# A transformer trunk mixing window attention, retention and gated MLP branches

A Trainium2 kernel in raw Bass, and a series of changes to it. Each change is traced through the code, then its result is given.

The kernel runs `depth` layers over 512 tokens, held as four tiles of 128 rows. Weight strips pass through three `raw` slots and three `w_hi`/`w_lo` slots, and PE forms each product with a weight strip from three matmuls (`mm3`) into eight PSUM banks. PE, ACT, Pool and DVE each walk the same list from `plan_schedule(depth)` and act on the entries that concern them. For the group `bv`, ACT copies the bank to SBUF, DVE sums each head, Pool centres and scales the tile in place, and PE then uses it in `ret_o`. All order between engines comes from named semaphores, most of whose wait counts are computed from layer, tile and schedule position.

## The inputs

The reference program's inputs, by name, type and shape:

~~~text
x: float32 [1, 512, 1024]
p: float32 [2, 1, 512, 256]
norm_mix_pre: float32 [2, 1024]
w_in: float32 [2, 1024, 2688]
gmlp_ln_w: float32 [2, 256]
gmlp_ln_b: float32 [2, 256]
gmlp_ws: float32 [2, 4, 128, 128]
gmlp_bs: float32 [2, 4, 128]
ret_gn_w: float32 [2, 384]
attn_sinks: float32 [2, 6]
w_out: float32 [2, 1024, 1024]
norm_mix_post: float32 [2, 1024]
norm_ffn_pre: float32 [2, 1024]
w_ffn_in: float32 [2, 1024, 5632]
w_ffn_out: float32 [2, 2816, 1024]
norm_ffn_post: float32 [2, 1024]
w_ple_gate: float32 [2, 1024, 1024]
w_ple_proj: float32 [2, 256, 1024]
ple_norm: float32 [2, 1024]
~~~

## The kernel

This version passes the check below. Parts that the changes do not touch are left out, as marked.

~~~python
import numpy as np
import concourse.bass as bass
from concourse import mybir
F32 = mybir.dt.float32
F32R = mybir.dt.float32r
BF16 = mybir.dt.bfloat16
I32 = mybir.dt.int32
ALU = mybir.AluOpType
ACT = mybir.ActivationFunctionType
AX = mybir.AxisListType
P = 128
D = 1024
S = 512
TILES = S // P
KD = D // P
HD = 64
A_HEADS = 4
B_HEADS = 6
C_HEADS = 6
BW = B_HEADS * HD
AW = A_HEADS * HD
FF = 2816
FCH = FF // P
PLE = 256
EPS = 1e-6
NEG = -1e30
SLOTS = 3
RAWS = 3
PIECE = 1024
GROUPS = {
# ... lines 31 to 38 left out
GNAMES = list(GROUPS)
def plan_strips():
    strips = []
    for g, (_, width) in GROUPS.items():
        n = 1 if width == 256 else 2
        strips += [("in", g, i) for i in range(n)]
    strips += [("out", None, i) for i in (3, 2, 1, 0)]
    strips += [("ffn", None, j) for j in range(FCH)]
    strips += [("fo", None, i) for i in range(FCH // 2)]
    strips += [("ple", None, 0)]
    strips += [("gate", None, i) for i in range(4)]
    return strips
STRIPS = plan_strips()
NS = len(STRIPS)
SIDX = {s: i for i, s in enumerate(STRIPS)}
def plan_mixers():
    at = {}
    def put(u, *e):
        at.setdefault(u, []).append(e)
# ... lines 58 to 70 left out
    return at
def plan_schedule(depth):
    ev = []
    strips = {kind: [s for s in STRIPS if s[0] == kind] for kind, _, _ in STRIPS}
# ... lines 75 to 77 left out
    def add(*e, lay=None):
        ev.append((layer if lay is None else lay, e))
    def mm(strip, m, lay=None):
        add("mm", strip, m, lay=lay)
    def close(strip):
        add("conv", SIDX[strip] + SLOTS)
    def tail(pair, renew, after):
# ... lines 85 to 202 left out
ACT_EVAC = ["ckv", "cq", "bv", "a", "bg"]
DVE_EVAC = ["bk", "bq"]
POSTS = ["mix", "ffn", "ple"]
TSTAGES = ["mix", "ffn", "gate"]
# ... lines 207 to 209 left out
    def angles(half, theta):
        inv = (1.0 / (f(theta) ** (np.arange(half, dtype=f) / f(half)))).astype(f)
        a = (pos[:, None] * inv[None, :]).astype(f).reshape(TILES, P, half).transpose(1, 0, 2)
        return np.cos(a).astype(f).reshape(P, -1), np.sin(a).astype(f).reshape(P, -1)
# ... lines 214 to 225 left out
TABLE_COLS = {}
# ... lines 227 to 231 left out
TABLE_W = _at
def build_trunk(nc, depth, x_in, p_t, pre_mix, w_in, ln_w, ln_b, ws_t, bs_t, gn_w, sinks, w_out,
                post_mix, pre_ffn, w_ffn_in, w_ffn_out, post_ffn, w_gate, w_ple, ple_norm,
                table, later, out):
    KB = 1024
    BASE = (nc.sbuf_base + 31) // 32 * 32
    def place(name, shape, dt, kb):
        return nc.alloc_sbuf_tensor_at(name, shape, dt, offset=BASE + int(kb * KB))
# ... lines 240 to 294 left out
    def T_(name):
        a, b = TABLE_COLS[name]
        return tab[:, a:b]
    tiny_at = [0]
    def small(n):
        a = tiny_at[0]
        tiny_at[0] += n
        return tiny[:, a:a + n]
# ... lines 303 to 328 left out
    banks = [nc.alloc_psum_tensor(f"bank{i}", [P, 512], F32) for i in range(8)]
    sems = {}
    def sem(name):
        sems[name] = nc.alloc_semaphore(name)
        return sems[name]
# ... lines 334 to 347 left out
    lo_ready = sem("lo_ready")
    mm_done = sem("mm_done")
    x_T = sem("x_T")
    h_hi_ready = sem("h_hi_ready")
    h_lo_ready = sem("h_lo_ready")
    post_sq = sem("post_sq")
    post_r = sem("post_r")
    x_new = sem("x_new")
    ple_ready = sem("ple_ready")
    pre_sq = sem("pre_sq")
    pre_r = sem("pre_r")
    xn_ready = sem("xn_ready")
    evac_act = sem("evac_act")
    evac_dve = sem("evac_dve")
    ck_roped = sem("ck_roped")
    cq_roped = sem("cq_roped")
    b_roped = sem("b_roped")
    v_summed = sem("v_summed")
    v_ready = sem("v_ready")
    state_zero = sem("state_zero")
    swa_T = sem("swa_T")
    swa_cT = sem("swa_cT")
    swa_cur = sem("swa_cur")
    swa_S = sem("swa_S")
    swa_prev = sem("swa_prev")
    swa_m = sem("swa_m")
    swa_exp = sem("swa_exp")
    swa_PT = sem("swa_PT")
    swa_PTm = sem("swa_PTm")
    swa_o = sem("swa_o")
    swa_yr = sem("swa_yr")
    ret_T = sem("ret_T")
    ret_kqT = sem("ret_kqT")
    ret_sc = sem("ret_sc")
    ret_scm = sem("ret_scm")
    ret_o = sem("ret_o")
    ret_kv = sem("ret_kv")
    ret_state = sem("ret_state")
    ret_oread = sem("ret_oread")
    ret_v = sem("ret_v")
    ret_r = sem("ret_r")
    ret_yr = sem("ret_yr")
    y_T = sem("y_T")
    y_hi_ready = sem("y_hi_ready")
    y_lo_ready = sem("y_lo_ready")
    ws_ready = sem("ws_ready")
    gm_v = sem("gm_v")
    gm_r = sem("gm_r")
    gm_vn = sem("gm_vn")
    gm_mix = sem("gm_mix")
    gm_ya = sem("gm_ya")
    silu_ready = sem("silu_ready")
    prod_ready = sem("prod_ready")
    mid_hi_ready = sem("mid_hi_ready")
    mid_lo_ready = sem("mid_lo_ready")
    p_hi_ready = sem("p_hi_ready")
    p_lo_ready = sem("p_lo_ready")
    sig_ready = sem("sig_ready")
    pool_step = sem("pool_step")
    pool_init = sem("pool_init")
    dve_step = sem("dve_step")
    schedule = plan_schedule(depth)
    order_mm = {(layer, *e[1:]): i for i, (layer, e) in enumerate(
        [entry for entry in schedule if entry[1][0] == "mm"])}
    last_use = {layer * NS + SIDX[strip]: i for (layer, strip, _), i in order_mm.items()}
    order_yT = []
    for layer, e in schedule:
        if e[0] in ("swa_yT", "ret_yT", "gmlp_yT"):
            order_yT += [(layer, e)] * (2 if e[0] == "gmlp_yT" else 1)
    def y_count(layer, e):
        return len(order_yT) - order_yT[::-1].index((layer, e))
    order_T = [(layer, *e[1:]) for layer, e in schedule if e[0] == "T"]
    def t_count(layer, stage, m, half=1):
        return 2 * order_T.index((layer, stage, m)) + half + 1
    order_post = [(layer, *e[1:]) for layer, e in schedule if e[0] == "post"]
    def post_count(layer, stage, m):
        return order_post.index((layer, stage, m)) + 1
    def post_used(n):
        layer, stage, m = order_post[n - 1]
        if stage == "ple":
            return ple_ready, layer * TILES + m + 1
        return x_new, x_count(layer, stage, m)
    def x_count(layer, stage, m):
        return layer * 3 * TILES + TSTAGES.index(stage) * TILES + m + 1
    def pre_count(layer, stage, m):
        return layer * 2 * TILES + (TILES if stage == "ffn" else 0) + m + 1
    def xn_count(layer, m):
        return layer * TILES + m + 1
    def mm_count(layer, strip, m):
        return order_mm[(layer, strip, m)] + 1
    def used_count(g):
        return last_use[g] + 1
    def group_final(gname):
        n = 1 if GROUPS[gname][1] == 256 else 2
        return ("in", gname, n - 1)
    def evac(layer, gname, m):
        if gname in ACT_EVAC:
            return evac_act, layer * 4 * len(ACT_EVAC) + 4 * ACT_EVAC.index(gname) + m + 1
        return evac_dve, layer * 4 * len(DVE_EVAC) + 4 * DVE_EVAC.index(gname) + m + 1
    def pieces(g):
        layer, (kind, name, i) = g // NS, STRIPS[g % NS]
        def view(w, k0, kn, c0, cn):
            return w[layer, k0 * P:(k0 + kn) * P, c0:c0 + cn].rearrange("(k p) c -> p k c", p=P)
        if kind == "in":
            c0, width = GROUPS[name]
            kn = KD // (1 if width == 256 else 2)
            return [view(w_in, i * kn + j * kn // 2, kn // 2, c0, width) for j in range(2)]
        if kind == "ffn":
            return [view(w_ffn_in, 0, KD, j * FF + i * P, P) for j in range(2)]
        w = {"out": w_out, "fo": w_ffn_out, "gate": w_gate, "ple": w_ple}[kind]
        return [view(w, 2 * i + j, 1, 0, D) for j in range(2)]
    def piece_size(g):
        kind, name, _ = STRIPS[g % NS]
        return GROUPS[name][1] * (4 if GROUPS[name][1] == 256 else 2) if kind == "in" else PIECE
    def in_parts(g, j):
        kind, name, i = STRIPS[g % NS]
        n = piece_size(g)
        if kind == "out" and 2 <= 2 * i + j < 5:
            return [(slice(0, n), gn_col[:, 2 * i + j - 2:2 * i + j - 1])]
        if kind != "in":
            return [(slice(0, n), None)]
        width = GROUPS[name][1]
        kn = n // width
        k0 = (i * 2 + j) * kn
        return [(slice(k * width, (k + 1) * width), mix_col[:, k0 + k:k0 + k + 1]) for k in range(kn)]
    def swa_bank(c, g):
        return banks[4 + 2 * (c % 2) + g]
    def ret_y_bank(c):
        return banks[7] if c < TILES - 1 else banks[5]
    with nc.Block() as block:
        @block.sync
        def _(sp):
            def load_x(m):
                sp.dma_start(x[:, m, :], x_in[m * P:(m + 1) * P, :]).then_inc(x_loaded[m], 16)
            sp.dma_start(tab[:, 0:P], table[:, 0:P]).then_inc(ident_loaded, 16)
            load_x(0)
            sp.dma_start(mix_col[:], pre_mix[0]).then_inc(mix_col_loaded, 16)
            for g in range(depth * NS):
                layer, s = divmod(g, NS)
                if s == 3:
                    if layer:
                        sp.wait_ge(mm_done, used_count((layer - 1) * NS + SIDX[("gate", None, 0)]))
                        sp.wait_ge(x_new, x_count(layer - 1, "ffn", 3))
                    sp.dma_start(wsT[:], ws_t[layer]).then_inc(ws_loaded, 16)
                    sp.dma_start(bs, bs_t[layer]).then_inc(params_loaded, 16)
                    sp.dma_start(snk, sinks[layer:layer + 1, :].partition_broadcast(P)).then_inc(params_loaded, 16)
                    sp.dma_start(gn_col[:], gn_w[layer]).then_inc(params_loaded, 16)
                    sp.dma_start(lnw[:], ln_w[layer:layer + 1, :].partition_broadcast(P)).then_inc(params_loaded, 16)
                    sp.dma_start(lnb[:], ln_b[layer:layer + 1, :].partition_broadcast(P)).then_inc(params_loaded, 16)
                if s == SIDX[("ffn", None, 0)]:
                    sp.wait_ge(ret_o, (layer + 1) * TILES)
# ... lines 499 to 503 left out
                if s == SIDX[("ple", None, 0)]:
                    sp.wait_ge(mm_done, used_count(layer * NS + SIDX[("fo", None, 5)]))
                    sp.dma_start(ple_w[:], ple_norm[layer:layer + 1, :].partition_broadcast(P)).then_inc(ple_w_loaded, 16)
                    if layer + 1 < depth:
# ... lines 508 to 523 left out
            for m in range(TILES):
                sp.wait_ge(x_new, x_count(depth - 1, "gate", m))
                sp.dma_start(out[m * P:(m + 1) * P, :], x[:, m, :]).then_inc(stored, 16)
            sp.wait_ge(stored, 16 * TILES)
        @block.tensor
        def _(pe):
            def mm3(out_ap, a_hi, a_lo, b_hi, b_lo, start, stop):
                pe.matmul(out_ap, a_hi, b_hi, start=start, stop=False, skip_group_check=True)
                pe.matmul(out_ap, a_hi, b_lo, start=False, stop=False, skip_group_check=True)
                return pe.matmul(out_ap, a_lo, b_hi, start=False, stop=stop, skip_group_check=True)
            def ts(m):
                return slice(m * P, (m + 1) * P)
            def mm_in(layer, g, strip, m):
                _, name, i = strip
                width = GROUPS[name][1]
                n = 1 if width == 256 else 2
                kn = KD // n
                if i == 0:
                    gi = GNAMES.index(name)
                    if gi:
                        pe.wait_ge(*evac(layer, GNAMES[gi - 1], m))
                    else:
                        pe.wait_ge(h_lo_ready, t_count(layer, "mix", m))
                hi = w_hi[g % SLOTS][:, 0:kn * width].rearrange("p (k c) -> p k c", k=kn)
                lo = w_lo[g % SLOTS][:, 0:kn * width].rearrange("p (k c) -> p k c", k=kn)
                for k in range(kn):
                    if k % (kn // 2) == 0:
                        pe.wait_ge(lo_ready, 2 * g + 1 + k // (kn // 2))
                    kk = i * kn + k
                    last = mm3(banks[m][:, 0:width], h_hi[:, kk, ts(m)], h_lo[:, kk, ts(m)],
                               hi[:, k, :], lo[:, k, :], kk == 0, kk == KD - 1)
                return last
            def mm_rows(a_hi, a_lo, k0, g, m, first, final):
                for k in range(2):
                    for half in range(2):
                        c = slice(k * D + half * 512, k * D + half * 512 + 512)
                        last = mm3(banks[2 * m + half][:, :], a_hi[:, k0 + k, ts(m)], a_lo[:, k0 + k, ts(m)],
                                   w_hi[g % SLOTS][:, c], w_lo[g % SLOTS][:, c],
                                   first and k == 0, final and k == 1)
                return last
            def mm_ffn(layer, g, strip, m):
                j = strip[2]
                cols = slice(0, S) if m is None else slice(m * S // 2, (m + 1) * S // 2)
                for part in range(2):
                    for k in range(KD):
                        c = slice(part * PIECE + k * P, part * PIECE + (k + 1) * P)
                        last = mm3(banks[2 * (j % 4) + part][:, cols], w_hi[g % SLOTS][:, c],
                                   w_lo[g % SLOTS][:, c], h_hi[:, k, cols], h_lo[:, k, cols],
                                   k == 0, k == KD - 1)
                return last
            def block_of(layer, strip, m):
                g = layer * NS + SIDX[strip]
                kind, _, i = strip
# ... lines 577 to 580 left out
                elif kind == "out":
                    if i == 3:
                        if m < 2:
                            pe.wait_ge(*evac(layer, GNAMES[-1], 2 * m + 1))
                        if m == 2:
                            pe.wait_ge(y_lo_ready, y_count(layer, ("ret_yT", 3)))
# ... lines 587 to 610 left out
                else:
                    if i == 0:
                        pe.wait_ge(ple_ready, layer * TILES + m + 1)
                    last = mm_rows(h_hi, h_lo, 2 * i, g, m, i == 0, i == 3)
                last.then_inc(mm_done, 1)
            def transposes(layer, stage, m):
                src = x[:, m, :]
# ... lines 618 to 633 left out
            def rows(g):
                return slice(HD * g, HD * (g + 1))
            pe.wait_ge(ident_loaded, 16)
            for layer, e in schedule:
# ... lines 638 to 707 left out
                            last = pe.transpose(banks[4 + i][:, j * P:(j + 1) * P],
                                                src[:, c, j * P:(j + 1) * P], T_("ident"))
                    last.then_inc(ret_T, 1)
                elif kind == "ret_sc":
                    c = e[1]
                    pe.wait_ge(ret_kqT, layer * TILES + c + 1)
                    for j in range(3):
                        for g in range(2):
                            last = pe.matmul(banks[4 + g][:, j * P:(j + 1) * P], kqT[rows(g), 0, j, :],
                                             kqT[rows(g), 1, j, :], start=True, stop=True,
                                             skip_group_check=True)
                    last.then_inc(ret_sc, 1)
                elif kind == "ret_o":
                    c = e[1]
                    pe.wait_ge(ret_scm, layer * TILES + c + 1)
                    pe.wait_ge(v_ready, layer * TILES + c + 1)
                    if c:
                        pe.wait_ge(ret_state, layer * 3 + c)
                    for j in range(3):
                        if c:
                            pe.matmul(banks[4][:, j * P:(j + 1) * P], kqT[:, 1, j, :], state[:, j, :],
                                      start=True, stop=False, skip_group_check=True)
                        for g in range(2):
                            cols = slice(j * P + g * HD, j * P + (g + 1) * HD)
                            last = pe.matmul(banks[4][:, cols], scm[:, g, j, :], bv[:, c, cols],
                                             start=(c == 0), stop=True, skip_group_check=True)
                    last.then_inc(ret_o, 1)
                    if c < TILES - 1:
                        for j in range(3):
                            last = pe.matmul(banks[5][:, j * P:(j + 1) * P], bk[:, c, j * P:(j + 1) * P],
                                             bv[:, c, j * P:(j + 1) * P], start=True, stop=True,
                                             skip_group_check=True)
                        last.then_inc(ret_kv, 1)
# ... lines 741 to 769 left out
        def _(act):
            def y_split(layer, e, bank, dst):
                n = y_count(layer, e)
                act.wait_ge(y_T, n)
                act.activation(dst, bank, ACT.Copy).then_inc(y_hi_ready, 1)
            def conv(g):
                if g >= depth * NS:
                    return
                n = piece_size(g)
                if g >= SLOTS:
                    act.wait_ge(mm_done, used_count(g - SLOTS))
                for j in range(2):
                    q = 2 * g + j
                    act.wait_ge(raw_loaded[q % RAWS], 16 * (q // RAWS + 1))
                    if j == 0 and g % NS == 0:
                        act.wait_ge(mix_col_loaded, 16 * (g // NS + 1))
                    if j == 0 and STRIPS[g % NS] == ("out", None, 2):
                        act.wait_ge(params_loaded, 16 * 5 * (g // NS + 1))
                    for cols, col in in_parts(g, j):
                        last = act.activation(w_hi[g % SLOTS][:, j * n + cols.start:j * n + cols.stop],
                                              raw[q % RAWS][:, cols], ACT.Copy,
                                              scale=1.0 if col is None else col)
                    last.then_inc(hi_ready, 1)
            squares = [0, 0]
            def after_squares():
                if squares[0]:
                    act.wait_ge(pre_sq, squares[0])
                if squares[1]:
                    act.wait_ge(post_sq, squares[1])
            def pre(layer, stage, m):
                n = pre_count(layer, stage, m)
                if layer == 0 and stage == "mix":
                    act.wait_ge(x_loaded[m], 16)
                elif stage == "mix":
# ... lines 804 to 809 left out
                squares[0] += 1
                act.activation(junk[:], x[:, m, :], ACT.Square, scale=D ** -0.5,
                               accum_out=ss_pre[n % 2]).then_inc(pre_sq, 1)
            def split_T(layer, stage, m):
                for half in range(2):
                    dst = h_hi[:, 4 * half:4 * half + 4, m * P:(m + 1) * P]
                    act.wait_ge(x_T, t_count(layer, stage, m, half))
                    src = banks[2 * m + half][:, :].rearrange("p (k t) -> p k t", k=4)
                    act.activation(dst, src, ACT.Copy).then_inc(h_hi_ready, 1)
            for layer, e in schedule:
                kind = e[0]
# ... lines 821 to 824 left out
                elif kind == "post":
                    _, stage, m = e
                    n = post_count(layer, stage, m)
                    strip = {"mix": ("out", None, 0), "ffn": ("fo", None, FCH // 2 - 1),
                             "ple": ("ple", None, 0)}[stage]
                    act.wait_ge(mm_done, mm_count(layer, strip, m))
                    if n > 2:
                        act.wait_ge(post_r, n - 2)
# ... lines 833 to 838 left out
                    if stage == "ffn" and m == 0:
                        act.wait_ge(p_loaded, 16 * (layer + 1))
                        act.activation(p_hi[:], p_raw[:], ACT.Copy).then_inc(p_hi_ready, 1)
                elif kind == "pre":
                    pre(layer, e[1], e[2])
                elif kind == "gated":
                    m = e[1]
                    act.wait_ge(mm_done, mm_count(layer, ("gate", None, 3), m))
                    if m or layer:
                        act.wait_ge(x_new, x_count(layer, "gate", m) - 1)
                    act.activation(sig[:, 0:512], banks[2 * m][:, :], ACT.Sigmoid)
                    act.activation(sig[:, 512:D], banks[2 * m + 1][:, :], ACT.Sigmoid).then_inc(sig_ready, 1)
                elif kind == "mid":
                    j = e[1]
                    act.wait_ge(mm_done, mm_count(layer, ("ffn", None, j), 1 if j < 3 else None))
                    if j or layer:
                        act.wait_ge(prod_ready, layer * FCH + j)
# ... lines 856 to 859 left out
                    act.activation(mid_hi[:, j, :], banks[2 * (j % 4) + 1][:, :],
                                   ACT.Copy).then_inc(mid_hi_ready, 1)
                elif kind == "swa_T":
                    c = e[1]
                    act.wait_ge(swa_T, layer * TILES + c + 1)
                    act.activation(cT[:, :, c * P:(c + 1) * P],
                                   banks[4][:, :].rearrange("p (k t) -> p k t", k=4),
                                   ACT.Copy).then_inc(swa_cT, 1)
                elif kind == "swa_cur":
                    c = e[1]
# ... lines 870 to 908 left out
                elif kind == "gmlp_yT":
                    n = y_count(layer, e)
                    for k in range(2):
                        act.wait_ge(y_T, n - 1 + k)
                        act.activation(y_hi[:, k, :], banks[6 + k][:, :], ACT.Copy).then_inc(y_hi_ready, 1)
                elif kind == "mm" and e[1][0] == "in":
                    _, strip, m = e
                    name = strip[1]
                    if strip != group_final(name) or name not in ACT_EVAC:
                        continue
                    act.wait_ge(mm_done, mm_count(layer, strip, m))
                    if name == "ckv":
                        act.wait_ge(pre_r, pre_count(layer, "mix", m))
                        act.activation(ck[:, m, :], banks[m][:, 0:P], ACT.Copy, scale=r_mix[m])
                        act.activation(cv[:, m, :], banks[m][:, P:2 * P], ACT.Copy, scale=r_mix[m]).then_inc(evac_act, 1)
                    elif name == "cq":
                        if m >= 2:
                            act.wait_ge(swa_T, layer * TILES + m - 1)
                        act.activation(cq[m % 2][:].rearrange("p (j g d) -> p g j d", j=3, g=2),
                                       banks[m][:, 0:BW].rearrange("p (g j d) -> p g j d", j=3, g=2),
                                       ACT.Copy, scale=r_mix[m]).then_inc(evac_act, 1)
                    elif name == "bv":
                        act.activation(bv[:, m, :], banks[m][:, 0:BW], ACT.Copy).then_inc(evac_act, 1)
                    elif name == "bg":
                        act.activation(bg[:, m, :], banks[m][:, 0:BW], ACT.Silu, scale=r_mix[m]).then_inc(evac_act, 1)
                    else:
                        if m == 0:
                            act.wait_ge(swa_prev, (layer + 1) * 3)
                        act.activation(uv[:, m, :], banks[m][:, :], ACT.Gelu_apprx_tanh,
                                       scale=r_mix[m]).then_inc(evac_act, 1)
        @block.gpsimd
        def _(pool):
            steps = [0]
            def step(ins):
                steps[0] += 1
                ins.then_inc(pool_step, 1)
                pool.wait_ge(pool_step, steps[0])
            pool.memset(half_neg, -0.5).then_inc(pool_init, 1)
            pool.memset(neg_big, NEG).then_inc(pool_init, 1)
            pool.wait_ge(pool_init, 2)
            def pre(layer, stage, m):
                n = pre_count(layer, stage, m)
                pool.wait_ge(pre_sq, n)
                if stage == "ffn" and xn_count(layer, m) > 2:
                    pool.wait_ge(xn_ready, xn_count(layer, m) - 2)
                if n > 1:
# ... lines 955 to 966 left out
            for layer, e in schedule:
                kind = e[0]
                if kind == "post":
# ... lines 970 to 973 left out
                    if n > 1:
                        pool.wait_ge(post_r, n - 1)
                    step(pool.tensor_scalar(t_post, ss_post[n % 2][:, 0:1], ss_post[n % 2][:, 1:2], EPS,
                                            ALU.add, ALU.add))
                    pool.tensor_tensor(r_post[n % 2], t_post, half_neg[:, 0:1], ALU.pow).then_inc(post_r, 1)
                elif kind == "pre":
                    pre(layer, e[1], e[2])
                elif kind == "swa_cur" and e[1] == 0:
                    if layer:
                        pool.wait_ge(x_new, x_count(layer - 1, "ffn", 3))
                    pool.memset(state[:], 0.0).then_inc(state_zero, 1)
                    pool.wait_ge(ws_loaded, 16 * (layer + 1))
                    pool.affine_select(out=wsT[:], in_=wsT[:], compare_op=ALU.is_ge, fill=0.0, base=0,
                                       pattern=[[0, A_HEADS], [1, P]],
                                       channel_multiplier=-1).then_inc(ws_ready, 1)
                elif kind == "mm" and e[1] == group_final("bv"):
                    m = e[2]
                    pool.wait_ge(v_summed, layer * TILES + m + 1)
                    v = bv[:, m, :].rearrange("p (h d) -> p h d", h=6)
                    step(pool.tensor_scalar(v_shift[m], v_sum[m], -1.0 / HD, None, ALU.mult))
                    pool.wait_ge(evac_act, evac(layer, "bv", m)[1])
                    step(pool.tensor_tensor(v, v, v_shift[m][:, :, None].to_broadcast([P, 6, HD]), ALU.add))
                    pool.tensor_tensor(v, v, s_v[m][:, :, None].to_broadcast([P, 6, HD]), ALU.mult).then_inc(v_ready, 1)
                elif kind == "ret_o":
                    c = e[1]
                    n = layer * TILES + c + 1
                    oc = ret_oc[:, c, :].rearrange("p (h d) -> p h d", h=6)
                    pool.wait_ge(ret_v, n)
                    if n > 1:
                        pool.wait_ge(ret_r, n - 1)
                    step(pool.tensor_tensor(rvt, rvar[c], s_o[c], ALU.mult))
                    step(pool.tensor_tensor(rvt, rvt, s_o[c], ALU.mult))
                    step(pool.tensor_scalar(rvt, rvt, 1.0 / HD, EPS, ALU.mult, ALU.add))
                    step(pool.tensor_tensor(rr, rvt, half_neg, ALU.pow))
                    step(pool.tensor_tensor(rr, rr, s_o[c], ALU.mult))
                    pool.tensor_tensor(oc, oc, rr[:, :, None].to_broadcast([P, 6, HD]), ALU.mult).then_inc(ret_r, 1)
                elif kind == "gmlp_v":
                    n = layer * TILES + e[1] + 1
# ... lines 1012 to 1014 left out
                    if n > 1:
                        pool.wait_ge(gm_r, n - 1)
                    step(pool.tensor_scalar(gvt, gvar, 1.0 / HD, EPS, ALU.mult, ALU.add))
                    pool.tensor_tensor(gr[e[1] % 2], gvt, half_neg[:, 0:A_HEADS], ALU.pow).then_inc(gm_r, 1)
        @block.vector
        def _(dve):
            counts = {}
            def done(ins, signal):
                counts[signal.name] = counts.get(signal.name, 0) + 1
                ins.then_inc(signal, 1)
                return signal, counts[signal.name]
            def landed(token):
                if token:
                    dve.wait_ge(*token)
            def step(ins):
                landed(done(ins, dve_step))
            def heads(ap, n):
                return ap.rearrange("p (h d) -> p h d", h=n)
            def conv(g):
# ... lines 1034 to 1049 left out
            def pre(layer, m):
                n = pre_count(layer, "ffn", m)
                dve.wait_ge(pre_r, n)
                if xn_count(layer, m) > 2:
                    lay, r = divmod(xn_count(layer, m) - 3, TILES)
                    dve.wait_ge(x_T, t_count(lay, "ffn", r))
                dve.wait_ge(pre_w_loaded, 16 * (layer + 1))
                done(dve.scalar_tensor_tensor(out=xn[(xn_count(layer, m) - 1) % 2][:], in0=x[:, m, :],
                                              scalar=r_pre[n % 2], in1=pre_w[:], op0=ALU.mult, op1=ALU.mult), xn_ready)
            def rope_full(layer, which, m):
                dst = (bk, bq)[which]
                xr = banks[m][:, 0:BW].rearrange("p (h s d) -> p h s d", h=6, s=2)
                ar = rope_a[:].rearrange("p (h s d) -> p h s d", h=6, s=2)
                br = rope_b[:].rearrange("p (h s d) -> p h s d", h=6, s=2)
                cos = T_("rcos")[:, m * 32:(m + 1) * 32][:, None, None, :].to_broadcast([P, 6, 2, 32])
                sin = T_("rsin")[:, m * 32:(m + 1) * 32][:, None, None, :].to_broadcast([P, 6, 2, 32])
                landed(spent.get("rope"))
                dve.tensor_tensor(ar, xr, cos, ALU.mult)
                landed(done(dve.tensor_tensor(br, xr, sin, ALU.mult), evac_dve))
                o = dst[:, m, :].rearrange("p (h s d) -> p h s d", h=6, s=2)
                dve.tensor_tensor(o[:, :, 0, :], ar[:, :, 0, :], br[:, :, 1, :], ALU.subtract)
                spent["rope"] = done(dve.tensor_tensor(o[:, :, 1, :], ar[:, :, 1, :], br[:, :, 0, :], ALU.add), b_roped)
            def rope_part(buf, n, m, signal):
                xr = heads(buf, n)[:, :, 0:16].rearrange("p h (s d) -> p h s d", s=2)
                ar = rope_a[:, 0:16 * n].rearrange("p (h s d) -> p h s d", h=n, s=2)
                br = rope_b[:, 0:16 * n].rearrange("p (h s d) -> p h s d", h=n, s=2)
                landed(spent.get("rope"))
                cos = T_("scos")[:, m * 8:(m + 1) * 8][:, None, None, :].to_broadcast([P, n, 2, 8])
                sin = T_("ssin")[:, m * 8:(m + 1) * 8][:, None, None, :].to_broadcast([P, n, 2, 8])
                dve.tensor_tensor(ar, xr, cos, ALU.mult)
                step(dve.tensor_tensor(br, xr, sin, ALU.mult))
                dve.tensor_tensor(xr[:, :, 0, :], ar[:, :, 0, :], br[:, :, 1, :], ALU.subtract)
                spent["rope"] = done(dve.tensor_tensor(xr[:, :, 1, :], ar[:, :, 1, :], br[:, :, 0, :], ALU.add), signal)
            def y_split(layer, e, bank, hi, lo):
                dve.wait_ge(y_hi_ready, y_count(layer, e))
                done(dve.tensor_tensor(lo, bank, hi.bitcast(F32), ALU.subtract), y_lo_ready)
            def mask3(ap):
                return ap[:, None, :].to_broadcast([P, 3, P])
            dve.wait_ge(pool_init, 2)
            spent = {}
            def split_T(layer, stage, m):
                for half in range(2):
                    src = banks[2 * m + half][:, :].rearrange("p (k t) -> p k t", k=4)
                    hi = h_hi[:, 4 * half:4 * half + 4, m * P:(m + 1) * P]
                    lo = h_lo[:, 4 * half:4 * half + 4, m * P:(m + 1) * P]
                    dve.wait_ge(h_hi_ready, t_count(layer, stage, m, half))
                    done(dve.tensor_tensor(lo, src, hi.bitcast(F32), ALU.subtract), h_lo_ready)
            for layer, e in schedule:
# ... lines 1098 to 1145 left out
                elif kind == "swa_prev":
                    c = e[1]
                    dve.wait_ge(swa_S, layer * TILES + c + 1)
                    if c == 0:
                        dve.wait_ge(params_loaded, 16 * 5 * (layer + 1))
                        dve.wait_ge(consts_loaded, 16)
                        landed(spent.get("nsnk"))
# ... lines 1153 to 1211 left out
                elif kind == "ret_norm":
                    c = e[1]
                    dve.wait_ge(evac_act, evac(layer, "bg", c)[1])
                    dve.wait_ge(ret_r, layer * TILES + c + 1)
                    done(dve.tensor_tensor(ret_y[:, c, :], ret_oc[:, c, :], bg[:, c, :], ALU.mult), ret_yr)
# ... lines 1217 to 1220 left out
                elif kind == "gmlp_v":
                    m = e[1]
                    dve.wait_ge(evac_act, evac(layer, "a", m)[1])
                    v = heads(uv[:, m, AW:2 * AW], A_HEADS)
                    step(dve.tensor_reduce(gmu, v, AX.X, ALU.add))
# ... lines 1226 to 1240 left out
                elif kind == "gmlp_mix":
                    dve.wait_ge(gm_mix, layer + 1)
                    for b in range(2):
                        mixed = banks[6 + b][:, :].rearrange("p (h c d) -> p h c d", h=2, c=TILES)
                        bias = bs[:, 2 * b:2 * b + 2, None, None].to_broadcast([P, 2, TILES, HD])
                        both = vn[:, :, 2 * b * HD:(2 * b + 2) * HD].rearrange("p c (h d) -> p h c d", h=2)
                        biased = done(dve.tensor_tensor(both, mixed, bias, ALU.add), dve_step)
                    landed(biased)
                    u = uv[:, :, 0:AW]
                    done(dve.tensor_tensor(u, u, vn[:], ALU.mult), gm_ya)
                elif kind == "gmlp_yT":
                    n = y_count(layer, e)
                    for k in range(2):
                        dve.wait_ge(y_hi_ready, n - 1 + k)
                        done(dve.tensor_tensor(y_lo[:, k, :], banks[6 + k][:, :], y_hi[:, k, :].bitcast(F32),
                                          ALU.subtract), y_lo_ready)
                elif kind == "mm" and e[1][0] == "in":
                    _, strip, m = e
                    name = strip[1]
                    if strip != group_final(name):
                        continue
                    if name == "ckv":
                        dve.wait_ge(table_loaded, 16)
                        dve.wait_ge(evac_act, evac(layer, name, m)[1])
                        rope_part(ck[:, m, :], 2, m, ck_roped)
                    elif name == "cq":
                        dve.wait_ge(evac_act, evac(layer, name, m)[1])
                        rope_part(cq[m % 2][:], 6, m, cq_roped)
                    elif name == "bv":
                        dve.wait_ge(evac_act, evac(layer, name, m)[1])
                        done(dve.tensor_reduce(v_sum[m], heads(bv[:, m, :], 6), AX.X, ALU.add), v_summed)
                    elif name in DVE_EVAC:
                        dve.wait_ge(mm_done, mm_count(layer, strip, m))
                        rope_full(layer, DVE_EVAC.index(name), m)
_ORDER = ["x_in", "p_t", "pre_mix", "w_in", "ln_w", "ln_b", "ws_t", "bs_t", "gn_w", "sinks", "w_out",
          "post_mix", "pre_ffn", "w_ffn_in", "w_ffn_out", "post_ffn", "w_gate", "w_ple", "ple_norm",
          "table", "later"]
def kernel(x, p, norm_mix_pre, w_in, gmlp_ln_w, gmlp_ln_b, gmlp_ws, gmlp_bs, ret_gn_w, attn_sinks,
           w_out, norm_mix_post, norm_ffn_pre, w_ffn_in, w_ffn_out, norm_ffn_post, w_ple_gate,
           w_ple_proj, ple_norm):
    import concourse.bacc as bacc
    from concourse.bass_utils import run_bass_kernel_spmd
    depth = w_in.shape[0]
    table, later = small_tables()
    values = {
        "x_in": np.asarray(x)[0],
        "p_t": np.asarray(p)[:, 0].transpose(0, 2, 1),
        "pre_mix": np.asarray(norm_mix_pre).reshape(depth, KD, P).transpose(0, 2, 1), "pre_ffn": norm_ffn_pre,
        "w_in": w_in, "ln_w": gmlp_ln_w, "ln_b": gmlp_ln_b,
        "ws_t": np.asarray(gmlp_ws).transpose(0, 3, 1, 2),
        "bs_t": np.asarray(gmlp_bs).transpose(0, 2, 1),
        "gn_w": np.asarray(ret_gn_w).reshape(depth, 3, P).transpose(0, 2, 1), "sinks": attn_sinks, "w_out": w_out, "post_mix": norm_mix_post,
        "w_ffn_in": w_ffn_in, "w_ffn_out": w_ffn_out, "post_ffn": norm_ffn_post,
        "w_gate": w_ple_gate, "w_ple": w_ple_proj, "ple_norm": ple_norm,
# ... lines 1295 to 1298 left out
    for name in _ORDER:
        a = np.ascontiguousarray(values[name])
        arrays[f"in_{name}"] = a
        args.append(nc.dram_tensor(f"in_{name}", a.shape, mybir.dt.from_np(a.dtype), kind="ExternalInput").ap())
    out = nc.dram_tensor("out", [S, D], F32, kind="ExternalOutput").ap()
# ... lines 1304 to 1307 left out
~~~

## The check

Each version is built for the chip and then run in the instruction-level simulator with its race detector on. The run must end, and the outputs must be finite and agree with the reference within bounds. A version can fail by a data race (a PSUM bank conflict among them), a semaphore race, a deadlock, NaN or inf, wrong values, a read of memory that it has not written, or a refusal by the build. The simulator fills memory that was never written with NaN and refuses most reads of bytes that still belong to an earlier tile.

## Change 1, to the kernel above

~~~diff
--- before.py
+++ after.py
@@ -363,7 +363,7 @@
     cq_roped = sem("cq_roped")
     b_roped = sem("b_roped")
     v_summed = sem("v_summed")
-    v_ready = sem("v_ready")
+    v_shifted = sem("v_shifted")
     state_zero = sem("state_zero")
     swa_T = sem("swa_T")
     swa_cT = sem("swa_cT")
@@ -720,8 +720,9 @@
                 elif kind == "ret_o":
                     c = e[1]
                     pe.wait_ge(ret_scm, layer * TILES + c + 1)
-                    pe.wait_ge(v_ready, layer * TILES + c + 1)
-                    if c:
+                    if c == 0:
+                        pe.wait_ge(evac_act, evac(layer, "bv", 3)[1])
+                    else:
                         pe.wait_ge(ret_state, layer * 3 + c)
                     for j in range(3):
                         if c:
@@ -928,7 +929,12 @@
                                        banks[m][:, 0:BW].rearrange("p (g j d) -> p g j d", j=3, g=2),
                                        ACT.Copy, scale=r_mix[m]).then_inc(evac_act, 1)
                     elif name == "bv":
-                        act.activation(bv[:, m, :], banks[m][:, 0:BW], ACT.Copy).then_inc(evac_act, 1)
+                        act.wait_ge(v_shifted, layer * TILES + m + 1)
+                        for hh in range(B_HEADS):
+                            c = slice(hh * HD, (hh + 1) * HD)
+                            last = act.activation(bv[:, m, c], banks[m][:, c], ACT.Identity,
+                                                  bias=v_shift[m][:, hh:hh + 1], scale=s_v[m][:, hh:hh + 1])
+                        last.then_inc(evac_act, 1)
                     elif name == "bg":
                         act.activation(bg[:, m, :], banks[m][:, 0:BW], ACT.Silu, scale=r_mix[m]).then_inc(evac_act, 1)
                     else:
@@ -989,11 +995,8 @@
                 elif kind == "mm" and e[1] == group_final("bv"):
                     m = e[2]
                     pool.wait_ge(v_summed, layer * TILES + m + 1)
-                    v = bv[:, m, :].rearrange("p (h d) -> p h d", h=6)
                     step(pool.tensor_scalar(v_shift[m], v_sum[m], -1.0 / HD, None, ALU.mult))
-                    pool.wait_ge(evac_act, evac(layer, "bv", m)[1])
-                    step(pool.tensor_tensor(v, v, v_shift[m][:, :, None].to_broadcast([P, 6, HD]), ALU.add))
-                    pool.tensor_tensor(v, v, s_v[m][:, :, None].to_broadcast([P, 6, HD]), ALU.mult).then_inc(v_ready, 1)
+                    pool.tensor_tensor(v_shift[m], v_shift[m], s_v[m], ALU.mult).then_inc(v_shifted, 1)
                 elif kind == "ret_o":
                     c = e[1]
                     n = layer * TILES + c + 1
@@ -1267,8 +1270,8 @@
                         dve.wait_ge(evac_act, evac(layer, name, m)[1])
                         rope_part(cq[m % 2][:], 6, m, cq_roped)
                     elif name == "bv":
-                        dve.wait_ge(evac_act, evac(layer, name, m)[1])
-                        done(dve.tensor_reduce(v_sum[m], heads(bv[:, m, :], 6), AX.X, ALU.add), v_summed)
+                        dve.wait_ge(mm_done, mm_count(layer, strip, m))
+                        done(dve.tensor_reduce(v_sum[m], heads(banks[m][:, 0:BW], 6), AX.X, ALU.add), v_summed)
                     elif name in DVE_EVAC:
                         dve.wait_ge(mm_done, mm_count(layer, strip, m))
                         rope_full(layer, DVE_EVAC.index(name), m)
~~~

The bv head sums are now taken from `banks[m]`, ACT writes `bv` centred and scaled in one `Identity` pass per head after `v_shifted`, and `ret_o` waits on `evac_act` instead of `v_ready`. Two things are to be checked: whether DVE's read of `banks[m]` is finished before ACT and the next group's matmuls use that bank, and whether `evac_act` at tile 3 covers every `bv` tile `ret_o` reads.

DVE waits for `mm_done` at `mm_count(layer, strip, m)`, reduces `banks[m][:, 0:BW]` and raises `v_summed`. Pool waits for `v_summed` at `layer * TILES + m + 1`, forms `v_shift[m]` under `step`, multiplies it by `s_v[m]` and raises `v_shifted`. ACT waits for that before its six `Identity` passes over the bank, and the sixth raises `evac_act`. The next group's first matmul into `banks[m]` waits for `evac(layer, GNAMES[gi - 1], m)`. DVE's read, ACT's reads and PE's writes therefore follow one another, and no link waits on a later one.

`ACT_EVAC` has five names of four tiles and `bv` has index 2, so `evac(layer, "bv", 3)` is `layer * 20 + 12`, and the bv tiles hold numbers 9 to 12. The diff removes Pool's two writes to `bv`; ACT's passes are the writers, and the Trainium skill's PSUM page gives ACT a strict FIFO queue. Count 12 thus covers all four tiles. PE passes it at `c == 0`, ahead of tiles 1 to 3 in its own program.

Verdict: it passes the check.

Result: the version passed the check.

## Change 2, to the kernel above

~~~diff
--- before.py
+++ after.py
@@ -720,8 +720,9 @@
                 elif kind == "ret_o":
                     c = e[1]
                     pe.wait_ge(ret_scm, layer * TILES + c + 1)
-                    pe.wait_ge(v_ready, layer * TILES + c + 1)
-                    if c:
+                    if c == 0:
+                        pe.wait_ge(evac_act, evac(layer, "bv", 3)[1])
+                    else:
                         pe.wait_ge(ret_state, layer * 3 + c)
                     for j in range(3):
                         if c:
~~~

In `ret_o`, PE no longer waits on `v_ready`; it waits on `evac_act` for bv tile 3 when `c` is 0, and on `ret_state` otherwise. Two things are to be checked: whether the `evac_act` count is reached only after the last write to the `bv` tile being read, and whether `ret_state` orders the later tiles' `bv` reads behind their writers.

ACT raises `evac_act` on its `Copy` of each bv tile. `ACT_EVAC` has five names of four tiles and `bv` has index 2, so `evac(layer, "bv", 3)` is `layer * 20 + 12`. Pool waits for its own tile's `evac_act` count before two in-place passes over `bv[:, m, :]`: an `ALU.add` of `v_shift[m]`, then an `ALU.mult` by `s_v[m]` that raises `v_ready`. The counts therefore mark the raw copies, and both Pool writes to a tile come after that tile's count. PE's other wait at `c == 0`, `ret_scm`, announces `scm`, which stems from products of `kqT`. The first matmul on `bv[:, c, cols]` can start while Pool's `ALU.mult` of that tile is outstanding, so read and write race.

For `c` from 1 to 3, `ret_state` guards `state`, the operand of the extra matmul there; it is no count of Pool's writes to tile `c`. For tile 3, Pool waits for the very count 12 that PE accepted. The read at `c == 0` stands first in PE's program, so the race appears there, and a chip could multiply uncentred, unscaled values.

Verdict: it fails with a data race.

Result: the version failed with a data race.

~~~text
RaceCondition: Single-core race (core 0)
READ(bv_76) without proper synchronization with prior op WRITE(bv_76) which is Pool instruction #28, but this READ is only synchronized with Pool instructions through #21.
Prior Instruction I-9333 :  PL TensorTensor wait:S[pool_step]>=10 out=[dt.float32@bv_76_set:[[1536, 128], [1, 384]]] in=[dt.float32@bv_76_set:[[1536, 128], [1, 384]], dt.float32@decay_68_set:[[96, 128], [1, 6], [0, 64]]] op=AluOpType.mult  update:S[v_ready]++1
Current Instruction I-1424 :  PE Matmult wait:S[evac_act]>=12 out=[dt.float32@bank4_set:[[512, 128], [1, 64]]] in=[dt.float32@bv_76_set:[[1536, 128], [1, 64]], dt.float32@scm_80_set:[[768, 128], [1, 128]]] start_tensor_calc=True stop_tensor_calc=True tile_size=(128, 128) tile_position=(0, 0) 
~~~

## Change 3, to the kernel above

~~~diff
--- before.py
+++ after.py
@@ -720,8 +720,9 @@
                 elif kind == "ret_o":
                     c = e[1]
                     pe.wait_ge(ret_scm, layer * TILES + c + 1)
-                    pe.wait_ge(v_ready, layer * TILES + c + 1)
-                    if c:
+                    if c == 0:
+                        pe.wait_ge(evac_act, evac(layer, "bv", 3)[1])
+                    else:
                         pe.wait_ge(ret_state, layer * 3 + c)
                     for j in range(3):
                         if c:
@@ -783,8 +784,6 @@
                     act.wait_ge(raw_loaded[q % RAWS], 16 * (q // RAWS + 1))
                     if j == 0 and g % NS == 0:
                         act.wait_ge(mix_col_loaded, 16 * (g // NS + 1))
-                    if j == 0 and STRIPS[g % NS] == ("out", None, 2):
-                        act.wait_ge(params_loaded, 16 * 5 * (g // NS + 1))
                     for cols, col in in_parts(g, j):
                         last = act.activation(w_hi[g % SLOTS][:, j * n + cols.start:j * n + cols.stop],
                                               raw[q % RAWS][:, cols], ACT.Copy,
~~~

PE's `v_ready` wait in `ret_o` is replaced by an `evac_act` wait at `c == 0`, and ACT's `params_loaded` wait before the second `out` strip's conversion is removed. Two things are to be checked: whether `gn_col` has landed for the layer before `conv` uses it as a scale, and whether the waits left in `ret_o` place its reads of `bv` after Pool's last write.

Five loads per layer raise `params_loaded` by 16 each, `gn_col` among them, so a full set is 80. In `in_parts`, `2 <= 2 * i + j < 5` holds first for strip `("out", None, 2)` with `j` equal to 0, which takes `gn_col[:, 2:3]`. The waits left in ACT's `conv` are `mm_done` for the slot, `raw_loaded` for the piece and `mix_col_loaded`. None of them counts the `gn_col` load itself. The second place decides the version whatever ACT knows of `gn_col`.

Pool writes `bv[:, m, :]` twice in place, adding `v_shift[m]` and multiplying by `s_v[m]`, and begins only after `pool.wait_ge(evac_act, evac(layer, "bv", m)[1])`. Its completion is `v_ready`, which `ret_o` no longer awaits. At `c == 0` PE waits for `ret_scm`, which covers `scm`, and for `evac_act` at `layer * 20 + 12`, which counts ACT's raw copies. PE's first read of `bv` is thus unordered against Pool's `ALU.mult` on the same tile: a data race that can feed unscaled values to the matmul.

Verdict: it fails with a data race.

Result: the version failed with a data race.

~~~text
RaceCondition: Single-core race (core 0)
READ(bv_76) without proper synchronization with prior op WRITE(bv_76) which is Pool instruction #28, but this READ is only synchronized with Pool instructions through #21.
Prior Instruction I-9331 :  PL TensorTensor wait:S[pool_step]>=10 out=[dt.float32@bv_76_set:[[1536, 128], [1, 384]]] in=[dt.float32@bv_76_set:[[1536, 128], [1, 384]], dt.float32@decay_68_set:[[96, 128], [1, 6], [0, 64]]] op=AluOpType.mult  update:S[v_ready]++1
Current Instruction I-1424 :  PE Matmult wait:S[evac_act]>=12 out=[dt.float32@bank4_set:[[512, 128], [1, 64]]] in=[dt.float32@bv_76_set:[[1536, 128], [1, 64]], dt.float32@scm_80_set:[[768, 128], [1, 128]]] start_tensor_calc=True stop_tensor_calc=True tile_size=(128, 128) tile_position=(0, 0) 
~~~
